# A change to a kernel

A Trainium2 kernel in Tile. Each change is traced through the code before it is run; then its result is given, and at the end why.

## The inputs

From the reference program:

~~~python
D_MODEL = 1024
BATCH = 1
SEQ = 1024
DEPTH = 2
HEAD_DIM = 64
DIFF_HEADS = D_MODEL // (4 * HEAD_DIM)
FOX_HEADS = D_MODEL // (2 * HEAD_DIM)
DIFF_QK = DIFF_HEADS * 2 * HEAD_DIM
DIFF_V = DIFF_HEADS * 2 * HEAD_DIM
FOX_QK = FOX_HEADS * HEAD_DIM
FOX_V = FOX_HEADS * HEAD_DIM
ATTN_IN_SPLIT = (DIFF_QK, DIFF_QK, DIFF_V, FOX_QK, FOX_QK, FOX_V, FOX_HEADS)
ATTN_IN_WIDTH = sum(ATTN_IN_SPLIT)
ATTN_OUT_WIDTH = DIFF_V + FOX_V
Q_BLOCK = 128
FORGET_BIAS_INIT = 3.0
RNN_BLOCK_W = 128
RNN_WIDTH = (4 * D_MODEL // 3) // RNN_BLOCK_W * RNN_BLOCK_W
RNN_BLOCKS = RNN_WIDTH // RNN_BLOCK_W
CONV_WIDTH = 4
RG_C = 8.0
D_FF = 4 * D_MODEL
PLE_DIM = 256
N_ATTN_LAYERS = (DEPTH + 1) // 2
N_REC_LAYERS = DEPTH // 2
NORM_EPS = 1e-6
SUBLN_EPS = 1e-5
kernel_name = "hybrid_diff_fox_rglru_block"
~~~

The reference program's inputs, by name, type and shape:

~~~text
x: float32 [1, 1024, 1024]
p: float32 [2, 1, 1024, 256]
ln_mix_pre: float32 [2, 1024]
ln_mix_post: float32 [2, 1024]
ln_mlp_pre: float32 [2, 1024]
ln_mlp_post: float32 [2, 1024]
mlp_w_up: float32 [2, 1024, 4096]
mlp_w_down: float32 [2, 4096, 1024]
ple_w_proj: float32 [2, 256, 1024]
ple_norm: float32 [2, 1024]
ple_w_gate: float32 [2, 1024, 1024]
attn_w_in: float32 [1, 1024, 3080]
attn_b_forget: float32 [1, 8]
attn_w_out: float32 [1, 1024, 1024]
diff_lambda_q1: float32 [1, 64]
diff_lambda_k1: float32 [1, 64]
diff_lambda_q2: float32 [1, 64]
diff_lambda_k2: float32 [1, 64]
diff_subln: float32 [1, 128]
rec_w_in: float32 [1, 1024, 2560]
rec_conv_w: float32 [1, 4, 1280]
rec_conv_b: float32 [1, 1280]
rec_wx: float32 [1, 10, 128, 128]
rec_bx: float32 [1, 1280]
rec_wa: float32 [1, 10, 128, 128]
rec_ba: float32 [1, 1280]
rec_a_param: float32 [1, 1280]
rec_w_out: float32 [1, 1280, 1024]
~~~

## The kernel

This version passes the check below.

~~~python
import math
from contextlib import ExitStack
import concourse.bass as bass
import concourse.tile as tile
from concourse import bass_utils, mybir
from concourse.masks import make_identity
from concourse._compat import with_exitstack
F32 = mybir.dt.float32
F32R = mybir.dt.float32r
BF16 = mybir.dt.bfloat16
AF = mybir.ActivationFunctionType
ALU = mybir.AluOpType
PSUM = bass.MemoryType.PSUM
DRAM = bass.MemoryType.DRAM
P = 128
S = 1024
D = 1024
NT = S // P
KB = D // P
HD = 64
DH = 4
FH = 8
PD = 256
FF = 4096
RW = 1280
RB = RW // P
EPS = 1e-6
SUB_EPS = 1e-5
LAM_INIT = 0.8 - 0.6 * math.exp(-0.3 * 0)
NEG = -1.0e30
BIG = 3.0e38
WE = 1056
@with_exitstack
def tile_hybrid_trunk(
    ctx: ExitStack,
    tc: tile.TileContext,
    x, p, ln_mix_pre, ln_mix_post, ln_mlp_pre, ln_mlp_post, mlp_w_up, mlp_w_down,
    ple_w_proj, ple_norm, ple_w_gate, attn_w_in, attn_b_forget, attn_w_out,
    diff_lambda_q1, diff_lambda_k1, diff_lambda_q2, diff_lambda_k2, diff_subln,
    rec_w_in, rec_conv_w, rec_conv_b, rec_wx, rec_bx, rec_wa, rec_ba,
    rec_a_param, rec_w_out,
    out,
    stop_after=None,
):
    nc = tc.nc
    def f32(ap):
        return ap.bitcast(F32)
    const = ctx.enter_context(tc.tile_pool(name="const", bufs=1))
    dram = ctx.enter_context(tc.tile_pool(name="dram", bufs=1, space=DRAM))
    upool = ctx.enter_context(tc.tile_pool(name="upool", bufs=1))
    wpool = ctx.enter_context(tc.tile_pool(name="wpool", bufs=3))
    ps = ctx.enter_context(tc.tile_pool(name="ps", bufs=2, space=PSUM))
    ident = const.tile([P, P], F32, name="ident")
    make_identity(nc, ident)
    nhalf = const.tile([P, 1], F32, name="nhalf")
    nc.vector.memset(nhalf, -0.5)
    onesm = const.tile([P, P], F32, name="onesm")
    nc.vector.memset(onesm, 1.0 / P)
    one1 = const.tile([P, 1], F32, name="one1")
    nc.vector.memset(one1, 1.0)
    u_h = [upool.tile([P, KB, 512], F32R, name=f"uh{t}") for t in range(2)]
    u_l = [upool.tile([P, KB, 512], F32R, name=f"ul{t}") for t in range(2)]
    hD = [dram.tile([P, D], F32, name=f"hD{t}") for t in range(NT)]
    eD = [[dram.tile([P, D], F32, name=f"eD{l}_{t}") for t in range(NT)] for l in range(2)]
    def mm_bank(i=0):
        return ps.tile([P, 512], F32, name="mm" if i % 2 == 0 else "tp")
    def split(dst_h, dst_l, src):
        nc.scalar.copy(out=dst_h, in_=src)
        nc.vector.tensor_tensor(out=dst_l, in0=src, in1=f32(dst_h), op=ALU.subtract)
    class W:
        pass
    wslots = [(wpool, "wA", 3)] * 3
    wcount = [0]
    def stage(src, a, n):
        raw = wpool.tile([P, WE], F32, name="wraw", bufs=2)
        pool, tag, nb = wslots[wcount[0] % len(wslots)]
        wcount[0] += 1
        wh = pool.tile([P, WE], F32R, name=tag + "h", bufs=nb)
        wl = pool.tile([P, WE], F32R, name=tag + "l", bufs=nb)
        tot = a * n
        nc.sync.dma_start(out=raw[:, :tot].rearrange("p (a n) -> p a n", n=n), in_=src)
        split(wh[:, :tot], wl[:, :tot], raw[:, :tot])
        w = W()
        w.h = wh[:, :tot].rearrange("p (a n) -> p a n", n=n)
        w.l = wl[:, :tot].rearrange("p (a n) -> p a n", n=n)
        return w
    def stage_k(wap, k0, nk, c0, ncol):
        src = wap[k0 * P:(k0 + nk) * P, c0:c0 + ncol].rearrange("(k q) c -> q k c", q=P)
        return stage(src, nk, ncol)
    def stage_row(wap, r0):
        return stage_k(wap, r0, 1, 0, D)
    def mm3(dst, lh, ll, rh, rl, start, stop):
        nc.tensor.matmul(dst, lh, rh, start=start, stop=False)
        nc.tensor.matmul(dst, lh, rl, start=False, stop=False)
        nc.tensor.matmul(dst, ll, rh, start=False, stop=stop)
    def feat_group(dst, w, th):
        for kb in range(KB):
            mm3(dst, w.h[:, kb, :], w.l[:, kb, :], u_h[th][:, kb, :], u_l[th][:, kb, :],
                kb == 0, kb == KB - 1)
    def tok_group(dst, tb, pick, nkb=KB, lhs=None):
        th, j = divmod(tb, 4)
        sl = slice(j * P, (j + 1) * P)
        for kb in range(nkb):
            if kb < KB:
                lh, ll = u_h[th][:, kb, sl], u_l[th][:, kb, sl]
            else:
                lh, ll = lhs(kb, th, sl)
            rh, rl = pick(kb)
            mm3(dst, lh, ll, rh, rl, kb == 0, kb == nkb - 1)
    def rms(small, junk, src, n=D, eps=EPS):
        ss = small.tile([P, 1], F32, name="ss", bufs=4)
        nc.scalar.activation(out=junk, in_=src, func=AF.Square, accum_out=ss)
        ms = small.tile([P, 1], F32, name="ms", bufs=4)
        nc.gpsimd.tensor_scalar(out=ms, in0=ss, scalar1=1.0 / n, scalar2=eps,
                                op0=ALU.mult, op1=ALU.add)
        rs = small.tile([P, 1], F32, name="rs", bufs=4)
        nc.gpsimd.tensor_tensor(out=rs, in0=ms, in1=nhalf, op=ALU.pow)
        return rs
    def scale_gain(dst, src, rs, g):
        nc.vector.scalar_tensor_tensor(out=dst, in0=src, scalar=rs, in1=g,
                                       op0=ALU.mult, op1=ALU.mult)
    def to_u(tb, n):
        th, j = divmod(tb, 4)
        for hf in range(2):
            tp = ps.tile([P, 512], F32, name="tp")
            for q in range(4):
                kb = hf * 4 + q
                nc.tensor.transpose(tp[:, q * P:(q + 1) * P], n[:, kb * P:(kb + 1) * P], ident)
            dh = u_h[th][:, hf * 4:(hf + 1) * 4, j * P:(j + 1) * P]
            dl = u_l[th][:, hf * 4:(hf + 1) * 4, j * P:(j + 1) * P]
            split(dh, dl, tp.rearrange("p (k t) -> p k t", t=P))
    pend = []
    def to_u_later(tb, n):
        pend.append((tb, n))
    def need_u(tbs):
        todo = [q for q in pend if q[0] in tbs]
        pend[:] = [q for q in pend if q[0] not in tbs]
        for tb, n in todo:
            to_u(tb, n)
    def bcast_row(dst, row):
        nc.sync.dma_start(out=dst, in_=row.broadcast_to(list(dst.shape)))
    def log_sigmoid(dst, z, work, nm):
        shp = list(z.shape)
        def t(n):
            return work.tile(shp, F32, name=f"{nm}_{n}")
        az, e, d, t1, t2, acc = t("az"), t("e"), t("d"), t("t1"), t("t2"), t("acc")
        nc.vector.scalar_tensor_tensor(out=az, in0=z, scalar=-1.0, in1=z, op0=ALU.mult, op1=ALU.max)
        nc.scalar.activation(out=e, in_=az, func=AF.Exp, scale=-1.0)
        nc.vector.tensor_scalar(out=d, in0=e, scalar1=2.0, scalar2=None, op0=ALU.add)
        nc.vector.reciprocal(out=d, in_=d)
        nc.vector.tensor_tensor(out=t1, in0=e, in1=d, op=ALU.mult)
        nc.vector.tensor_tensor(out=t2, in0=t1, in1=t1, op=ALU.mult)
        nc.vector.memset(acc, 1.0 / 17.0)
        for k in range(15, 0, -2):
            nc.vector.tensor_tensor(out=acc, in0=acc, in1=t2, op=ALU.mult)
            nc.vector.tensor_scalar(out=acc, in0=acc, scalar1=1.0 / k, scalar2=None, op0=ALU.add)
        nc.vector.tensor_tensor(out=acc, in0=acc, in1=t1, op=ALU.mult)
        nc.vector.tensor_scalar(out=d, in0=z, scalar1=0.0, scalar2=None, op0=ALU.min)
        nc.vector.scalar_tensor_tensor(out=dst, in0=acc, scalar=-2.0, in1=d, op0=ALU.mult, op1=ALU.add)
    cols = const.tile([P, 81], F32, name="cols")
    lsp = const.tile([P, RB], F32, name="lsp")
    nlsp = const.tile([P, RB], F32, name="nlsp")
    bfg = const.tile([P, FH], F32, name="bfg")
    neglam = const.tile([P, 1], F32, name="neglam")
    CW, CB, BX, BA, AP_, SUB = 0, 40, 50, 60, 70, 80
    def setup_small(work):
        rows = work.tile([81, P], F32, name="rows")
        nc.sync.dma_start(out=rows[0:40, :], in_=rec_conv_w[0].rearrange("j (n q) -> (j n) q", q=P))
        for off, ap in ((CB, rec_conv_b), (BX, rec_bx), (BA, rec_ba), (AP_, rec_a_param)):
            nc.sync.dma_start(out=rows[off:off + RB, :], in_=ap[0].rearrange("(n q) -> n q", q=P))
        nc.sync.dma_start(out=rows[80:81, :], in_=diff_subln)
        tp = ps.tile([P, 512], F32, name="tp")
        nc.tensor.transpose(tp[:, 0:81], rows, ident[0:81, 0:81])
        nc.scalar.copy(out=cols, in_=tp[:, 0:81])
        log_sigmoid(lsp, cols[:, AP_:AP_ + RB], work, "la")
        nc.vector.tensor_scalar(out=lsp, in0=lsp, scalar1=8.0, scalar2=None, op0=ALU.mult)
        nc.vector.tensor_scalar(out=nlsp, in0=lsp, scalar1=-1.0, scalar2=None, op0=ALU.mult)
        nc.vector.tensor_scalar(out=cols[:, SUB:SUB + 1], in0=cols[:, SUB:SUB + 1],
                                scalar1=1.0 - LAM_INIT, scalar2=None, op0=ALU.mult)
        bcast_row(bfg, attn_b_forget)
        lv = work.tile([P, 4, HD], F32, name="lv")
        for i, ap in enumerate((diff_lambda_q1, diff_lambda_k1, diff_lambda_q2, diff_lambda_k2)):
            bcast_row(lv[:, i, :], ap)
        ls = work.tile([P, 2], F32, name="ls")
        pr = work.tile([P, HD], F32, name="pr")
        for i in range(2):
            nc.vector.tensor_tensor_reduce(out=pr, in0=lv[:, 2 * i, :], in1=lv[:, 2 * i + 1, :],
                                           scale=1.0, scalar=0.0, op0=ALU.mult, op1=ALU.add,
                                           accum_out=ls[:, i:i + 1])
        nc.scalar.activation(out=ls, in_=ls, func=AF.Exp)
        nc.vector.tensor_tensor(out=neglam, in0=ls[:, 1:2], in1=ls[:, 0:1], op=ALU.subtract)
        nc.vector.tensor_scalar(out=neglam, in0=neglam, scalar1=-LAM_INIT, scalar2=None, op0=ALU.add)
    def ple_setup(layer, work, pt_tag=("pt", 2), ph_tag="pth_", pl_tag="ptl_", hl_bufs=2, e_tag=("erow", 2)):
        wt, g_ = [], []
        def one(tb):
            if not wt:
                raw = wpool.tile([P, WE], F32, name="wraw", bufs=2)
                g_.append(raw[:, 0:D])
                bcast_row(g_[0], ple_norm[layer:layer + 1, :])
                wt.extend(stage_row(ple_w_proj[layer], r) for r in range(2))
            pt = work.tile([P, PD], F32, name=pt_tag[0], bufs=pt_tag[1])
            nc.sync.dma_start(out=pt, in_=p[layer, 0, tb * P:(tb + 1) * P, :])
            tp = ps.tile([P, 512], F32, name="tp")
            for q in range(2):
                nc.tensor.transpose(tp[:, q * P:(q + 1) * P], pt[:, q * P:(q + 1) * P], ident)
            ph = work.tile([P, PD], F32R, name=ph_tag, bufs=hl_bufs)
            pl = work.tile([P, PD], F32R, name=pl_tag, bufs=hl_bufs)
            split(ph, pl, tp[:, 0:PD])
            acc = ps.tile([P, D], F32, name="sc")
            for nh in range(2):
                cs = slice(nh * 512, (nh + 1) * 512)
                for k in range(2):
                    ks = slice(k * P, (k + 1) * P)
                    mm3(acc[:, cs], ph[:, ks], pl[:, ks], wt[k].h[:, 0, cs], wt[k].l[:, 0, cs],
                        k == 0, k == 1)
            e = work.tile([P, D], F32, name=e_tag[0], bufs=e_tag[1])
            rs = rms(work, e, acc)
            scale_gain(e, acc, rs, g_[0])
            nc.sync.dma_start(out=eD[layer][tb], in_=e)
        return one
    def mixer_attention():
        qD = [dram.tile([P, S], F32, name=f"qD{b}") for b in range(8)]
        kD = [dram.tile([P, S], F32, name=f"kD{b}") for b in range(8)]
        vD = [dram.tile([S, 256], F32, name=f"vD{b}") for b in range(4)]
        oD = [dram.tile([P, S], F32, name=f"oD{b}") for b in range(8)]
        offs = [P * (q * (q + 1)) // 2 for q in range(NT + 1)]
        frD = dram.tile([FH, offs[NT]], F32, name="frD")
        w_in = attn_w_in[0]
        with ExitStack() as cx:
            at = cx.enter_context(tc.tile_pool(name="at", bufs=1))
            zt = at.tile([P, NT, FH], F32, name="zt")
            def feat_tile(c0, dst, scale):
                ws = []
                def group(th):
                    if not ws:
                        ws.append(stage_k(w_in, 0, KB, c0, P))
                    acc = mm_bank()
                    need_u(range(th * 4, th * 4 + 4))
                    feat_group(acc, ws[0], th)
                    st = at.tile([P, 512], F32, name="st", bufs=2)
                    nc.scalar.mul(out=st, in_=acc, mul=scale)
                    nc.sync.dma_start(out=dst[:, th * 512:(th + 1) * 512], in_=st)
                return [lambda th=th: group(th) for th in range(2)]
            def tok_chunk(c0, dst, extra=0):
                n = 256 + extra
                ws = []
                def group(tb):
                    if not ws:
                        ws.extend(stage_k(w_in, 4 * i, 4, c0, n) for i in range(2))
                    acc = mm_bank()
                    need_u([tb])
                    tok_group(acc[:, 0:n], tb,
                              lambda kb: (ws[kb // 4].h[:, kb % 4, :], ws[kb // 4].l[:, kb % 4, :]))
                    st = at.tile([P, 512], F32, name="st", bufs=2)
                    nc.scalar.copy(out=st[:, 0:256], in_=acc[:, 0:256])
                    nc.sync.dma_start(out=dst[tb * P:(tb + 1) * P, :], in_=st[:, 0:256])
                    if extra:
                        nc.vector.tensor_tensor(out=zt[:, tb, :], in0=acc[:, 256:n], in1=bfg, op=ALU.add)
                return [lambda tb=tb: group(tb) for tb in range(NT)]
            def load_dup(src, m):
                d = at.tile([P, S], F32, name="dup", bufs=3)
                for hf in range(2):
                    nc.sync.dma_start(out=d[hf * HD:(hf + 1) * HD, :], in_=src[m * HD:(m + 1) * HD, :])
                return d
            def load_map(blk, m):
                kd = load_dup(kD[blk], m)
                kh = at.tile([P, S], F32R, name="kh", bufs=3)
                kl = at.tile([P, S], F32R, name="kl", bufs=3)
                nc.scalar.copy(out=kh, in_=kd)
                nc.gpsimd.tensor_tensor(out=kl, in0=kd, in1=f32(kh), op=ALU.subtract)
                qd = load_dup(qD[blk], m)
                qs = at.tile([P, S], F32R, name="qs", bufs=3)
                nc.scalar.copy(out=qs, in_=qd)
                nc.gpsimd.tensor_tensor(out=qs[HD:P, :], in0=qd[HD:P, :], in1=f32(qs[HD:P, :]),
                                        op=ALU.subtract)
                return kh, kl, qs
            def load_v(c, c0):
                vr = at.tile([P, NT, P], F32, name="dup", bufs=3)
                nc.sync.dma_start(out=vr, in_=vD[c].rearrange("(k q) e -> q k e", q=P)[:, :, c0:c0 + P])
                return vr
            def softmax(mp, qb, bias):
                kh, kl, qs = mp
                w = (qb + 1) * P
                sps = ps.tile([P, D], F32, name="sc")
                ql = qs[:, qb * P:(qb + 1) * P]
                for c0 in range(0, w, 512):
                    c1 = min(w, c0 + 512)
                    nc.tensor.matmul(sps[:, c0:c1], ql, kh[:, c0:c1], start=True, stop=False)
                    nc.tensor.matmul(sps[:, c0:c1], ql, kl[:, c0:c1], start=False, stop=True)
                sn = at.tile([P, S], F32, name="sn", bufs=5)
                nm = at.tile([P, 1], F32, name="nm", bufs=6)
                nc.vector.tensor_tensor_reduce(out=sn[:, :w], in0=sps[:, :w], in1=bias, scale=-1.0,
                                               scalar=BIG, op0=ALU.add, op1=ALU.min, accum_out=nm)
                z = at.tile([P, 1], F32, name="z", bufs=6)
                nc.scalar.activation(out=sn[:, :w], in_=sn[:, :w], func=AF.Exp, scale=-1.0,
                                     bias=nm, accum_out=z)
                r = at.tile([P, 1], F32, name="r", bufs=6)
                nc.vector.reciprocal(out=r, in_=z)
                return sn, r
            def attend(g, prob, av, terms):
                def turn(i):
                    tp = ps.tile([P, 512], F32, name="tp")
                    n = 512 if i < g else 384
                    blocks = [(2 * i, 0, 0), (2 * i, 1, 1), (2 * i + 1, 0, 2), (2 * i + 1, 1, 3)]
                    if i == g:
                        blocks = [(2 * i, 0, 0), (2 * i, 1, 1), (2 * i + 1, 1, 2)]
                    for kb, j, pos in blocks:
                        nc.tensor.transpose(tp[:, pos * P:(pos + 1) * P],
                                            prob[j][:, kb * P:(kb + 1) * P], ident)
                    th = at.tile([P, 512], F32R, name="pth", bufs=3)
                    tl = at.tile([P, 512], F32R, name="ptl", bufs=3)
                    split(th[:, :n], tl[:, :n], tp[:, :n])
                    return th, tl
                def product(i, pt):
                    for kk in range(2):
                        kb = 2 * i + kk
                        full = not (i == g and kk == 1)
                        rc = slice(kk * 256, kk * 256 + (256 if full else P))
                        oc = slice(0, 256) if full else slice(P, 256)
                        for t, (lh, which) in enumerate(terms):
                            nc.tensor.matmul(av[:, oc], lh[:, kb, :], pt[which][:, rc],
                                             start=(kb == 0 and t == 0),
                                             stop=(kb == 2 * g + 1 and t == len(terms) - 1))
                prev = turn(0)
                for i in range(1, g + 1):
                    cur = turn(i)
                    product(i - 1, prev)
                    prev = cur
                product(g, prev)
            class Diff:
                def __init__(self, h):
                    self.h = h
                def load(self):
                    h = self.h
                    self.bias = at.tile([P, S], F32, name="bias", bufs=2)
                    slope = 2.0 ** (-8.0 * (h + 1) / DH)
                    nc.gpsimd.iota(self.bias, pattern=[[1, S]], base=-(S - P), channel_multiplier=-1,
                                   allow_small_or_imprecise_dtypes=True)
                    nc.vector.tensor_scalar(out=self.bias, in0=self.bias, scalar1=slope, scalar2=None,
                                            op0=ALU.mult)
                    nc.gpsimd.affine_select(out=self.bias, in_=self.bias, pattern=[[-1, S]],
                                            compare_op=ALU.is_ge, fill=NEG, base=S - P,
                                            channel_multiplier=1)
                    self.mp = [load_map(h, m) for m in range(2)]
                    vr = load_v(h // 2, (h % 2) * P)
                    self.vh = at.tile([P, NT, P], F32R, name="vh")
                    self.vl = at.tile([P, NT, P], F32R, name="vl")
                    split(self.vh, self.vl, vr)
                def scores(self, g):
                    prob = []
                    for j in range(2):
                        qb = 2 * g + j
                        w = (qb + 1) * P
                        b = self.bias[:, S - w:S]
                        p0, r0 = softmax(self.mp[0], qb, b)
                        p1, r1 = softmax(self.mp[1], qb, b)
                        c1 = at.tile([P, 1], F32, name="c1", bufs=4)
                        nc.vector.tensor_tensor(out=c1, in0=r1, in1=neglam, op=ALU.mult)
                        nc.scalar.mul(out=p0[:, :w], in_=p0[:, :w], mul=r0)
                        nc.vector.scalar_tensor_tensor(out=p0[:, :w], in0=p1[:, :w], scalar=c1,
                                                       in1=p0[:, :w], op0=ALU.mult, op1=ALU.add)
                        prob.append(p0)
                    return prob
                def values(self, g, prob):
                    h = self.h
                    av = mm_bank()[:, 0:256]
                    attend(g, prob, av, [(self.vh, 0), (self.vh, 1), (self.vl, 0)])
                    o = at.tile([P, 256], F32, name="ot", bufs=2)
                    nc.scalar.copy(out=o, in_=av)
                    def norm():
                        tq = ps.tile([P, 512], F32, name="tp")
                        for j in range(2):
                            nc.tensor.transpose(tq[:, j * P:(j + 1) * P], o[:, j * P:(j + 1) * P], ident)
                        oq = at.tile([P, 256], F32, name="oq", bufs=2)
                        for j in range(2):
                            js = slice(j * P, (j + 1) * P)
                            rs = rms(at, oq[:, js], tq[:, js], n=P, eps=SUB_EPS)
                            nc.vector.tensor_scalar(out=oq[:, js], in0=tq[:, js], scalar1=rs, scalar2=None,
                                                    op0=ALU.mult)
                        def back():
                            tb_ = ps.tile([P, 512], F32, name="tp")
                            for j in range(2):
                                nc.tensor.transpose(tb_[:, j * P:(j + 1) * P], oq[:, j * P:(j + 1) * P], ident)
                            of = at.tile([P, 256], F32, name="of", bufs=2)
                            nc.scalar.mul(out=of, in_=tb_[:, 0:256], mul=cols[:, SUB:SUB + 1])
                            nc.sync.dma_start(out=oD[h][:, g * 256:(g + 1) * 256], in_=of)
                        later.append(back)
                    later.append(norm)
            class Fox:
                def __init__(self, h, direct):
                    self.h, self.direct = h, direct
                def load(self):
                    pr, s = divmod(self.h, 2)
                    self.pr, self.s = pr, s
                    self.mn, self.lw = ((slice(0, HD), slice(HD, P)) if s == 0 else
                                        (slice(HD, P), slice(0, HD)))
                    self.mp = load_map(4 + pr, s)
                    vr = load_v(2 + pr // 2, (pr % 2) * P)
                    self.vs = at.tile([P, NT, P], F32R, name="vh" if s == 0 else "vl")
                    split(self.vs[:, :, self.mn], self.vs[:, :, self.lw], vr[:, :, s * HD:(s + 1) * HD])
                def scores(self, g):
                    prob = []
                    for j in range(2):
                        qb = 2 * g + j
                        w = (qb + 1) * P
                        b = at.tile([P, S], F32, name="bias", bufs=2)
                        nc.sync.dma_start(out=b[:, :w],
                                          in_=frD[self.h:self.h + 1, offs[qb]:offs[qb] + w].broadcast_to([P, w]))
                        nc.gpsimd.affine_select(out=b[:, w - P:w], in_=b[:, w - P:w], pattern=[[-1, P]],
                                                compare_op=ALU.is_ge, fill=NEG, base=0,
                                                channel_multiplier=1)
                        pq, r = softmax(self.mp, qb, b[:, :w])
                        nc.vector.tensor_scalar(out=pq[:, :w], in0=pq[:, :w], scalar1=r, scalar2=None,
                                                op0=ALU.mult)
                        prob.append(pq)
                    return prob
                def values(self, g, prob):
                    mn, lw = self.mn, self.lw
                    av = mm_bank()[:, 0:256]
                    attend(g, prob, av, [(self.vs, 0), (self.vs, 1)])
                    tmp = at.tile([P, 256], F32, name="ot", bufs=2)
                    nc.scalar.copy(out=tmp[mn, :], in_=av[lw, :])
                    o = at.tile([P, 256], F32, name="of", bufs=2)
                    nc.vector.tensor_tensor(out=o[mn, :], in0=av[mn, :], in1=tmp[mn, :], op=ALU.add)
                    if self.direct:
                        th, cc = divmod(g, 2)
                        cs = slice(cc * 256, (cc + 1) * 256)
                        split(u_h[th][mn, 4 + self.pr, cs], u_l[th][mn, 4 + self.pr, cs], o[mn, :])
                    else:
                        nc.sync.dma_start(out=oD[4 + self.pr][mn, g * 256:(g + 1) * 256], in_=o[mn, :])
            def forget_bias():
                lf = at.tile([P, NT, FH], F32, name="lf")
                log_sigmoid(lf, zt, at, "lf")
                fr = at.tile([P, S], F32, name="dup", bufs=3)
                tp = ps.tile([P, D], F32, name="sc")
                for tb in range(NT):
                    nc.tensor.transpose(tp[0:FH, tb * P:(tb + 1) * P], lf[:, tb, :], ident)
                nc.scalar.copy(out=fr[0:FH, :], in_=tp[0:FH, :])
                cum = at.tile([P, S], F32, name="dup", bufs=3)
                nc.vector.tensor_tensor_scan(out=cum[0:FH, :], data0=one1[0:FH, :].to_broadcast([FH, S]),
                                             data1=fr[0:FH, :], initial=0.0, op0=ALU.mult, op1=ALU.add)
                for qb in range(NT):
                    w = (qb + 1) * P
                    rel = at.tile([P, S], F32, name="sn", bufs=5)
                    nc.vector.tensor_scalar(out=rel[0:FH, :w], in0=cum[0:FH, :w], scalar1=-1.0,
                                            scalar2=cum[0:FH, qb * P:qb * P + 1], op0=ALU.mult, op1=ALU.add)
                    nc.sync.dma_start(out=frD[:, offs[qb]:offs[qb] + w], in_=rel[0:FH, :w])
            def reload():
                for b in (0, 1, 2, 3, 6, 7, 4):
                    t = at.tile([P, S], F32, name="dup", bufs=3)
                    nc.sync.dma_start(out=t, in_=oD[b])
                    for th in range(2):
                        cs = slice(th * 512, (th + 1) * 512)
                        split(u_h[th][:, b, :], u_l[th][:, b, :], t[:, cs])
            def feats(blk):
                c = blk * P if blk < 4 else 1536 + (blk - 4) * P
                return feat_tile(c, qD[blk], HD ** -0.5), feat_tile(c + 512, kD[blk], 1.0)
            order = [0, 1, 2, 3, 6, 7, 4, 5]
            heads = {b: [Diff(b)] if b < 4 else [Fox(2 * (b - 4) + s, b == 5) for s in range(2)]
                     for b in order}
            vchunk = {0: (1024, 0, 0), 2: (1280, 1, 0), 6: (2816, 3, FH), 4: (2560, 2, 0)}
            def block_work(blk):
                q, k = feats(blk)
                w = q + k
                if blk in vchunk:
                    c0, i, ex = vchunk[blk]
                    v = tok_chunk(c0, vD[i], extra=ex)
                    w = (v + [forget_bias] + w) if ex else (w + v)
                return w
            q, k = feats(0)
            c0, i, ex = vchunk[0]
            for f in [q[0], k[0], q[1], k[1]] + tok_chunk(c0, vD[i]):
                f()
            ple = ple_setup(0, at, ("st", 2), "pth", "ptl", 3, ("dup", 3))
            work_of = {b: block_work(order[n + 1]) if n + 1 < len(order) else
                       [lambda tb=tb: ple(tb) for tb in range(NT)] for n, b in enumerate(order)}
            units = [(b, hd, g) for b in order for hd in heads[b] for g in range(4)]
            left = {b: len([1 for u in units if u[0] == b]) for b in order}
            later = []
            loaded = set()
            def ensure(hd):
                if id(hd) not in loaded:
                    loaded.add(id(hd))
                    hd.load()
            ensure(units[0][1])
            probs = {0: units[0][1].scores(0)}
            for i, (blk, hd, g) in enumerate(units):
                work = work_of[blk]
                def fill(frac):
                    k = math.ceil(len(work) / max(1, left[blk] - 1) * frac)
                    for _ in range(min(k, len(work))):
                        work.pop(0)()
                if left[blk] == 1:
                    fill(1e9)
                if i + 1 < len(units):
                    _, nhd, ng = units[i + 1]
                    ensure(nhd)
                    probs[i + 1] = nhd.scores(ng)
                fill(0.5)
                run, later[:] = later[:], []
                for f in run:
                    f()
                hd.values(g, probs.pop(i))
                fill(1.0)
                left[blk] -= 1
                if blk == 5 and left[blk] == 7:
                    reload()
    def mixer_recurrent(hyD):
        w_in = rec_w_in[0]
        HALO = 3
        with ExitStack() as cx:
            rp = cx.enter_context(tc.tile_pool(name="rp", bufs=1))
            g1 = ple_setup(1, rp)
            def col(off, n):
                return cols[:, off + n:off + n + 1]
            for c in range(RB // 2):
                blks = (2 * c, 2 * c + 1)
                ys, xcs, xhs, gxs, gas, a_s = {}, {}, {}, {}, {}, {}
                wxr = {n: stage_k(w_in, 0, KB, RW + n * P, P) for n in blks}
                xrs = {n: rp.tile([P, HALO + S], F32, name="xr", bufs=2) for n in blks}
                order = [(n, th) for th in range(2) for n in blks] if c == 0 else \
                        [(n, th) for n in blks for th in range(2)]
                for n, th in order:
                    if th == 0:
                        nc.vector.memset(xrs[n][:, 0:HALO], 0.0)
                    need_u(range(th * 4, th * 4 + 4))
                    acc = mm_bank(th)
                    feat_group(acc, wxr[n], th)
                    nc.scalar.copy(out=xrs[n][:, HALO + th * 512:HALO + (th + 1) * 512], in_=acc)
                for n in blks:
                    xr = xrs[n]
                    xc = rp.tile([P, S], F32, name="xc", bufs=2)
                    nc.scalar.activation(out=xc, in_=xr[:, HALO:HALO + S], func=AF.Identity,
                                         scale=col(CW + 3 * RB, n), bias=col(CB, n))
                    for j in range(3):
                        nc.vector.scalar_tensor_tensor(out=xc, in0=xr[:, j:j + S], scalar=col(CW + j * RB, n),
                                                       in1=xc, op0=ALU.mult, op1=ALU.add)
                    xcs[n] = xc
                    xh = rp.tile([P, S], F32R, name="xh", bufs=2)
                    xl = rp.tile([P, S], F32R, name="xl", bufs=2)
                    split(xh, xl, xc)
                    xhs[n] = (xh, xl)
                for n in blks:
                    w = stage_k(w_in, 0, KB, n * P, P)
                    y = rp.tile([P, S], F32, name="y", bufs=3)
                    for th in range(2):
                        acc = mm_bank(th)
                        feat_group(acc, w, th)
                        nc.scalar.activation(out=y[:, th * 512:(th + 1) * 512], in_=acc,
                                             func=AF.Gelu_apprx_tanh)
                    ys[n] = y
                    wg = wpool.tile([P, WE], F32, name="wraw", bufs=2)
                    nc.sync.dma_start(out=wg[:, 0:P], in_=rec_wx[0, n])
                    nc.sync.dma_start(out=wg[:, P:2 * P], in_=rec_wa[0, n])
                    wgh = rp.tile([P, 2 * P], F32R, name="wgh", bufs=2)
                    wgl = rp.tile([P, 2 * P], F32R, name="wgl", bufs=2)
                    split(wgh, wgl, wg[:, 0:2 * P])
                    gx = rp.tile([P, S], F32, name="gx", bufs=3)
                    ga = rp.tile([P, S], F32, name="ga", bufs=2)
                    xh, xl = xhs[n]
                    for i, (dst, boff) in enumerate(((gx, BX), (ga, BA))):
                        acc = ps.tile([P, D], F32, name="sc")
                        ks = slice(i * P, (i + 1) * P)
                        for th in range(2):
                            cs = slice(th * 512, (th + 1) * 512)
                            mm3(acc[:, cs], wgh[:, ks], wgl[:, ks], xh[:, cs], xl[:, cs], True, True)
                        nc.scalar.activation(out=dst, in_=acc, func=AF.Sigmoid, bias=col(boff, n))
                    gxs[n], gas[n] = gx, ga
                for n in blks:
                    a = rp.tile([P, S], F32, name="a", bufs=2)
                    nc.scalar.activation(out=a, in_=gas[n], func=AF.Exp, scale=lsp[:, n:n + 1])
                    nc.scalar.activation(out=gas[n], in_=gas[n], func=AF.Tanh, scale=nlsp[:, n:n + 1])
                    a_s[n] = a
                    m2 = rp.tile([P, S], F32, name="m2", bufs=1)
                    nc.scalar.activation(out=m2, in_=a, func=AF.Square)
                    nc.vector.scalar_tensor_tensor(out=gas[n], in0=m2, scalar=1.0, in1=gas[n],
                                                   op0=ALU.add, op1=ALU.mult)
                    nc.vector.tensor_tensor(out=gxs[n], in0=gxs[n], in1=xcs[n], op=ALU.mult)
                for n in blks:
                    nc.scalar.activation(out=gas[n], in_=gas[n], func=AF.Sqrt)
                    nc.vector.memset(gas[n][:, 0:1], 1.0)
                    nc.vector.tensor_tensor(out=gxs[n], in0=gxs[n], in1=gas[n], op=ALU.mult)
                    hs = rp.tile([P, S], F32, name="hs", bufs=2)
                    nc.vector.tensor_tensor_scan(out=hs, data0=a_s[n], data1=gxs[n], initial=0.0,
                                                 op0=ALU.mult, op1=ALU.add)
                    nc.vector.tensor_tensor(out=hs, in0=hs, in1=ys[n], op=ALU.mult)
                    nc.sync.dma_start(out=hyD[n], in_=hs)
            for tb in range(NT):
                g1(tb)
    class Main:
        def __init__(self, mp):
            self.mp = mp
            self.acc = [mp.tile([P, D], F32, name=f"acc{t}") for t in range(NT)]
            wslots.extend([(mp, "wB", 2)] * 2)
        def gain(self, row):
            g = self.mp.tile([P, D], F32, name="gain", bufs=2)
            bcast_row(g, row)
            return g
        def hrow(self, src=None):
            t = self.mp.tile([P, D], F32, name="hrow", bufs=4)
            if src is not None:
                nc.sync.dma_start(out=t, in_=src)
            return t
        def post(self, tb, g, src):
            h = self.hrow(src)
            junk = self.mp.tile([P, 512], F32, name="r", bufs=2).bitcast(BF16)
            a = self.acc[tb]
            rs = rms(self.mp, junk, a)
            scale_gain(a, a, rs, g)
            nc.vector.tensor_tensor(out=h, in0=h, in1=a, op=ALU.add)
            return h
        def pre(self, tb, g, h):
            a = self.acc[tb]
            rs = rms(self.mp, a, h)
            scale_gain(a, h, rs, g)
            to_u_later(tb, a)
        def tok_product(self, wap, nkb, evac, lhs=None):
            for nh in range(2):
                w = [stage_k(wap, 2 * i, 2, nh * 512, 512) for i in range(nkb // 2)]
                for tb in range(NT):
                    acc = mm_bank(tb)
                    if nh == 0:
                        need_u([tb])
                    tok_group(acc, tb, lambda kb: (w[kb // 2].h[:, kb % 2, :], w[kb // 2].l[:, kb % 2, :]),
                              nkb, lhs)
                    if nh == 1:
                        need_u(range(0, tb - 1))
                    evac(tb, nh, acc)
        def mlp(self, layer, done):
            NSC = FF // 512
            for c in range(NSC):
                hid, ws = {}, {}
                order = [(fb, th) for fb in range(4) for th in range(2)]
                if c == 0:
                    order = [(0, 0), (1, 0), (0, 1), (1, 1)] + order[4:]
                for fb, th in order:
                    if fb not in ws:
                        ws[fb] = stage_k(mlp_w_up[layer], 0, KB, c * 512 + fb * P, P)
                    if c == 0:
                        need_u(range(th * 4, th * 4 + 4))
                    acc = mm_bank(th)
                    feat_group(acc, ws[fb], th)
                    r = self.mp.tile([P, 512], F32, name="r", bufs=2)
                    hh = self.mp.tile([P, 512], F32R, name="hh", bufs=8)
                    hl = self.mp.tile([P, 512], F32R, name="hl", bufs=8)
                    nc.scalar.activation(out=r, in_=acc, func=AF.Relu)
                    nc.scalar.activation(out=hh, in_=r, func=AF.Square)
                    nc.vector.tensor_tensor(out=acc, in0=r, in1=r, op=ALU.mult)
                    nc.vector.tensor_tensor(out=hl, in0=acc, in1=f32(hh), op=ALU.subtract)
                    hid[fb, th] = (hh, hl)
                wd = [stage_row(mlp_w_down[layer], c * 4 + k) for k in range(4)]
                for tb in range(NT):
                    th, j = divmod(tb, 4)
                    sl = slice(j * P, (j + 1) * P)
                    acc = ps.tile([P, D], F32, name="sc")
                    for nh in range(2):
                        cs = slice(nh * 512, (nh + 1) * 512)
                        for k in range(4):
                            hh, hl = hid[k, th]
                            mm3(acc[:, cs], hh[:, sl], hl[:, sl], wd[k].h[:, 0, cs], wd[k].l[:, 0, cs],
                                k == 0, k == 3)
                    if c == 0:
                        nc.vector.tensor_copy(out=self.acc[tb], in_=acc)
                    else:
                        nc.vector.tensor_tensor(out=self.acc[tb], in0=acc, in1=self.acc[tb], op=ALU.add)
                    if c == NSC - 1:
                        need_u(range(0, tb - 1))
                        done(tb)
        def mlp_and_ple(self, layer, last):
            g1 = self.gain(ln_mlp_post[layer:layer + 1, :])
            def after_mlp(tb):
                h = self.post(tb, g1, hD[tb])
                nc.sync.dma_start(out=hD[tb], in_=h)
                to_u_later(tb, h)
            self.mlp(layer, after_mlp)
            g2 = None if last else self.gain(ln_mix_pre[layer + 1:layer + 2, :])
            def gate(tb, nh, acc):
                cs = slice(nh * 512, (nh + 1) * 512)
                a = self.acc[tb]
                e = self.mp.tile([P, 512], F32, name="hh", bufs=8)
                h = self.mp.tile([P, 512], F32, name="hl", bufs=8)
                nc.sync.dma_start(out=e, in_=eD[layer][tb][:, cs])
                nc.sync.dma_start(out=h, in_=hD[tb][:, cs])
                sg = self.mp.tile([P, 512], F32, name="r", bufs=2)
                nc.scalar.activation(out=sg, in_=acc, func=AF.Sigmoid)
                nc.vector.tensor_tensor(out=e, in0=e, in1=sg, op=ALU.mult)
                nc.vector.tensor_tensor(out=a[:, cs], in0=h, in1=e, op=ALU.add)
                if last:
                    nc.sync.dma_start(out=out[0, tb * P:(tb + 1) * P, cs], in_=a[:, cs])
                elif nh == 1:
                    nc.sync.dma_start(out=hD[tb], in_=a)
                    n = self.hrow()
                    rs = rms(self.mp, n, a)
                    scale_gain(n, a, rs, g2)
                    to_u_later(tb, n)
            self.tok_product(ple_w_gate[layer], KB, gate)
        def mix_out(self, layer, wap, nkb, src, lhs=None):
            g1 = self.gain(ln_mix_post[layer:layer + 1, :])
            g2 = self.gain(ln_mlp_pre[layer:layer + 1, :])
            def after(tb, nh, acc):
                nc.scalar.copy(out=self.acc[tb][:, nh * 512:(nh + 1) * 512], in_=acc)
                if nh == 1:
                    h = self.post(tb, g1, src(tb))
                    nc.sync.dma_start(out=hD[tb], in_=h)
                    self.pre(tb, g2, h)
            self.tok_product(wap, nkb, after, lhs=lhs)
    with tc.tile_pool(name="start", bufs=1) as sp:
        g = sp.tile([P, D], F32, name="g0")
        xts = [sp.tile([P, D], F32, name=f"xt{t}") for t in range(NT)]
        for tb in range(NT):
            nc.sync.dma_start(out=xts[tb], in_=x[0, tb * P:(tb + 1) * P, :])
            if tb == 0:
                bcast_row(g, ln_mix_pre[0:1, :])
        for tb in range(NT):
            n = sp.tile([P, D], F32, name="xn", bufs=3)
            rs = rms(sp, n, xts[tb])
            scale_gain(n, xts[tb], rs, g)
            to_u(tb, n)
        setup_small(sp)
    mixer_attention()
    with tc.tile_pool(name="main0", bufs=1) as mp:
        m = Main(mp)
        m.mix_out(0, attn_w_out[0], KB, lambda tb: x[0, tb * P:(tb + 1) * P, :])
        m.mlp_and_ple(0, False)
        del wslots[3:]
    hyD = [dram.tile([P, S], F32, name=f"hyD{n}") for n in range(RB)]
    mixer_recurrent(hyD)
    with tc.tile_pool(name="main1", bufs=1) as mp:
        m = Main(mp)
        extra = {}
        for n in range(RB):
            t = m.hrow(hyD[n])
            for th in range(2):
                cs = slice(th * 512, (th + 1) * 512)
                if n < KB:
                    split(u_h[th][:, n, :], u_l[th][:, n, :], t[:, cs])
                else:
                    hh = mp.tile([P, 512], F32R, name="hh", bufs=8)
                    hl = mp.tile([P, 512], F32R, name="hl", bufs=8)
                    split(hh, hl, t[:, cs])
                    extra[n, th] = (hh, hl)
        m.mix_out(1, rec_w_out[0], RB, lambda tb: hD[tb],
                  lhs=lambda kb, th, sl: (extra[kb, th][0][:, sl], extra[kb, th][1][:, sl]))
        m.mlp_and_ple(1, True)
_INS = ['x', 'p', 'ln_mix_pre', 'ln_mix_post', 'ln_mlp_pre', 'ln_mlp_post', 'mlp_w_up', 'mlp_w_down',
        'ple_w_proj', 'ple_norm', 'ple_w_gate', 'attn_w_in', 'attn_b_forget', 'attn_w_out',
        'diff_lambda_q1', 'diff_lambda_k1', 'diff_lambda_q2', 'diff_lambda_k2', 'diff_subln',
        'rec_w_in', 'rec_conv_w', 'rec_conv_b', 'rec_wx', 'rec_bx', 'rec_wa', 'rec_ba',
        'rec_a_param', 'rec_w_out']
_OUTS = [((1, 1024, 1024), 'float32')]
def kernel(**inputs):
    import numpy as _np
    import concourse.bacc as _bacc
    import concourse.tile as _tile
    from concourse import mybir as _mybir
    from concourse.bass_utils import run_bass_kernel_spmd as _run
    nc = _bacc.Bacc("TRN2", target_bir_lowering=False, num_devices=1)
    arrays, args = {}, []
    for name in _INS:
        a = _np.ascontiguousarray(inputs[name])
        arrays[f"in_{name}_dram"] = a
        args.append(nc.dram_tensor(f"in_{name}_dram", a.shape, _mybir.dt.from_np(a.dtype), kind="ExternalInput").ap())
    for i, (shape, dtype) in enumerate(_OUTS):
        dt = _mybir.dt.from_np(_np.dtype(dtype))
        args.append(nc.dram_tensor(f"out_{i}_dram", shape, dt, kind="ExternalOutput").ap())
    with _tile.TileContext(nc) as tc:
        tile_hybrid_trunk(tc, *args)
    r = _run(nc, [arrays], core_ids=[0])
    got = tuple(r.results[0][f"out_{i}_dram"] for i in range(len(_OUTS)))
    return got[0]
~~~

## The check

Each version is built for the chip and then run in the instruction-level simulator with its race detector on. The run must end, and the outputs must be finite and agree with the reference within bounds. A version can fail by a data race, a semaphore race, a deadlock, NaN or inf, wrong values, a read of memory that it has not written, or a refusal by the build. The simulator fills memory that was never written with NaN and refuses most reads of bytes that still belong to an earlier tile. Tile gives a tile its slot at its first write; tiles of one tag take their slots in the order in which the code first writes them, while other ready work may be reordered; a deadlock over slots is found when the kernel is built.

## Change 1, to the kernel above

~~~diff
--- before.py
+++ after.py
@@ -328,8 +328,8 @@
                     prev = cur
                 product(g, prev)
             class Diff:
-                def __init__(self, h):
-                    self.h = h
+                def __init__(self, h, direct):
+                    self.h, self.direct = h, direct
                 def load(self):
                     h = self.h
                     self.bias = at.tile([P, S], F32, name="bias", bufs=2)
@@ -381,14 +381,23 @@
                             tb_ = ps.tile([P, 512], F32, name="tp")
                             for j in range(2):
                                 nc.tensor.transpose(tb_[:, j * P:(j + 1) * P], oq[:, j * P:(j + 1) * P], ident)
-                            of = at.tile([P, 256], F32, name="of", bufs=2)
-                            nc.scalar.mul(out=of, in_=tb_[:, 0:256], mul=cols[:, SUB:SUB + 1])
-                            nc.sync.dma_start(out=oD[h][:, g * 256:(g + 1) * 256], in_=of)
+                            sub = cols[:, SUB:SUB + 1]
+                            if self.direct:
+                                th, cc = divmod(g, 2)
+                                cs = slice(cc * 256, (cc + 1) * 256)
+                                dh, dl = u_h[th][:, h, cs], u_l[th][:, h, cs]
+                                nc.scalar.mul(out=dh, in_=tb_[:, 0:256], mul=sub)
+                                nc.vector.scalar_tensor_tensor(out=dl, in0=tb_[:, 0:256], scalar=sub, in1=f32(dh),
+                                                               op0=ALU.mult, op1=ALU.subtract)
+                            else:
+                                of = at.tile([P, 256], F32, name="of", bufs=2)
+                                nc.scalar.mul(out=of, in_=tb_[:, 0:256], mul=sub)
+                                nc.sync.dma_start(out=oD[h][:, g * 256:(g + 1) * 256], in_=of)
                         later.append(back)
                     later.append(norm)
             class Fox:
-                def __init__(self, h, direct):
-                    self.h, self.direct = h, direct
+                def __init__(self, h):
+                    self.h = h
                 def load(self):
                     pr, s = divmod(self.h, 2)
                     self.pr, self.s = pr, s
@@ -422,12 +431,7 @@
                     nc.scalar.copy(out=tmp[mn, :], in_=av[lw, :])
                     o = at.tile([P, 256], F32, name="of", bufs=2)
                     nc.vector.tensor_tensor(out=o[mn, :], in0=av[mn, :], in1=tmp[mn, :], op=ALU.add)
-                    if self.direct:
-                        th, cc = divmod(g, 2)
-                        cs = slice(cc * 256, (cc + 1) * 256)
-                        split(u_h[th][mn, 4 + self.pr, cs], u_l[th][mn, 4 + self.pr, cs], o[mn, :])
-                    else:
-                        nc.sync.dma_start(out=oD[4 + self.pr][mn, g * 256:(g + 1) * 256], in_=o[mn, :])
+                    nc.sync.dma_start(out=oD[4 + self.pr][mn, g * 256:(g + 1) * 256], in_=o[mn, :])
             def forget_bias():
                 lf = at.tile([P, NT, FH], F32, name="lf")
                 log_sigmoid(lf, zt, at, "lf")
@@ -446,7 +450,7 @@
                                             scalar2=cum[0:FH, qb * P:qb * P + 1], op0=ALU.mult, op1=ALU.add)
                     nc.sync.dma_start(out=frD[:, offs[qb]:offs[qb] + w], in_=rel[0:FH, :w])
             def reload():
-                for b in (0, 1, 2, 3, 6, 7, 4):
+                for b in (4, 5, 6, 7, 0, 1, 2):
                     t = at.tile([P, S], F32, name="dup", bufs=3)
                     nc.sync.dma_start(out=t, in_=oD[b])
                     for th in range(2):
@@ -455,21 +459,21 @@
             def feats(blk):
                 c = blk * P if blk < 4 else 1536 + (blk - 4) * P
                 return feat_tile(c, qD[blk], HD ** -0.5), feat_tile(c + 512, kD[blk], 1.0)
-            order = [0, 1, 2, 3, 6, 7, 4, 5]
-            heads = {b: [Diff(b)] if b < 4 else [Fox(2 * (b - 4) + s, b == 5) for s in range(2)]
+            order = [6, 7, 4, 5, 0, 1, 2, 3]
+            heads = {b: [Diff(b, b == 3)] if b < 4 else [Fox(2 * (b - 4) + s) for s in range(2)]
                      for b in order}
-            vchunk = {0: (1024, 0, 0), 2: (1280, 1, 0), 6: (2816, 3, FH), 4: (2560, 2, 0)}
+            vchunk = {6: (2816, 3, FH), 4: (2560, 2, 0), 0: (1024, 0, 0), 2: (1280, 1, 0)}
             def block_work(blk):
                 q, k = feats(blk)
                 w = q + k
                 if blk in vchunk:
                     c0, i, ex = vchunk[blk]
-                    v = tok_chunk(c0, vD[i], extra=ex)
-                    w = (v + [forget_bias] + w) if ex else (w + v)
+                    w = w + tok_chunk(c0, vD[i], extra=ex)
                 return w
-            q, k = feats(0)
-            c0, i, ex = vchunk[0]
-            for f in [q[0], k[0], q[1], k[1]] + tok_chunk(c0, vD[i]):
+            q, k = feats(6)
+            c0, i, ex = vchunk[6]
+            v = tok_chunk(c0, vD[i], extra=ex)
+            for f in v + [forget_bias] + q + k:
                 f()
             ple = ple_setup(0, at, ("st", 2), "pth", "ptl", 3, ("dup", 3))
             work_of = {b: block_work(order[n + 1]) if n + 1 < len(order) else
@@ -503,8 +507,12 @@
                 hd.values(g, probs.pop(i))
                 fill(1.0)
                 left[blk] -= 1
-                if blk == 5 and left[blk] == 7:
+                if blk == 3 and left[blk] == 3:
                     reload()
+            for _ in range(2):
+                run, later[:] = later[:], []
+                for f in run:
+                    f()
     def mixer_recurrent(hyD):
         w_in = rec_w_in[0]
         HALO = 3
@@ -763,7 +771,7 @@
     for i, (shape, dtype) in enumerate(_OUTS):
         dt = _mybir.dt.from_np(_np.dtype(dtype))
         args.append(nc.dram_tensor(f"out_{i}_dram", shape, dt, kind="ExternalOutput").ap())
-    with _tile.TileContext(nc) as tc:
+    with _tile.TileContext(nc, schedule_with_timeline_sim=True) as tc:
         tile_hybrid_trunk(tc, *args)
     r = _run(nc, [arrays], core_ids=[0])
     got = tuple(r.results[0][f"out_{i}_dram"] for i in range(len(_OUTS)))
~~~

### Trace

1. Hunks in order.
   - `Diff.__init__` gains `direct`.
   - `back()` gains a branch that writes `u_h[th][:, h, cs]` and `u_l[th][:, h, cs]` straight from PSUM tag `tp`. The other branch keeps tag `of` and `oD[h]`.
   - `Fox` loses `direct` and always stores to `oD[4 + self.pr]`.
   - `reload` now loops over `(4, 5, 6, 7, 0, 1, 2)`, tag `dup`.
   - `order` becomes `[6, 7, 4, 5, 0, 1, 2, 3]`. `vchunk` keeps the same entries in a new order, and `block_work` no longer places `forget_bias`.
   - The prologue runs block 6's v chunk, `forget_bias`, q and k.
   - The reload trigger becomes `blk == 3 and left[blk] == 3`, followed by a two-pass drain of `later`.
   - `TileContext` gets `schedule_with_timeline_sim=True`.

2. Are the operands of the direct branch legal? `nc.scalar.mul(out=dh, in_=tb_[:, 0:256], mul=sub)` reads PSUM and writes a [P, 256] fp32r SBUF slice. The vector instruction has `in0` in PSUM, `in1=f32(dh)` in SBUF, and a [P, 1] SBUF scalar. The Trainium skill allows VectorE at most one tensor input from PSUM, and only `in0` is in PSUM. The value is `tb_*sub - dh`, the low part. For g = 0..3, `divmod(g, 2)` gives th 0,0,1,1 and columns 0:256, 256:512, 0:256, 256:512, so block 3 of u is covered. Legal and complete.

3. Does the prologue supply what the first Fox heads read? `tok_chunk(2816, vD[3], extra=8)` writes `zt[:, tb, :]` for tb 0..7 from columns 256:264, with `bfg` written earlier in `setup_small`. `forget_bias` then reads `zt` and stores every `frD` segment. q and k fill `qD[6]`, `kD[6]`. Fox head 4 has pr = 2, so `load_v(2 + 2 // 2, ...)` reads `vD[3]`. All are written beforehand.

4. Are the later blocks' inputs in time? Work under block 7 is `block_work(4)`: q, k and `vD[2]`, used by pr 0 and 1. Under block 5 comes block 0 with `vD[0]`, and under block 1 comes block 2 with `vD[1]`. At the last unit `if left[blk] == 1: fill(1e9)` empties the list before `ensure(nhd)`. Sources precede their readers.

5. Could slots lock at the switch from Fox to Diff 0? At unit (5, second head, 3) the load needs two slots each of `kh`, `kl`, `qs`. The running Fox map holds one of three, so two are free once the previous head's readers finish. Tags `vh` and `vl` have one slot. `vl` is still held by the running Fox head until its `values`, which comes later in the code. Meanwhile `vr` holds one `dup` slot. That `values` uses `mm`, `tp`, `pth`, `ptl`, `ot`, `of` and the already computed `prob`. It needs neither `dup` nor Diff's V, so no cycle closes. `bias` has two slots; the Fox biases are released after their softmax, and each Diff keeps one.

6. Does `reload` overwrite u while features still need it? Block 3's features run as work under block 2, finished by the flush at unit (2,3). Work under block 3 is `ple`, which reads `p`, not u. No feature read follows `reload`.

7. Is every `oD` row block complete when `reload` reads it? The Fox stores sit directly in `values`, so blocks 4..7 are complete. The Diff stores are deferred twice: `later.append(norm)` in `values`, then `later.append(back)` inside `norm`. Each unit runs `run, later[:] = later[:], []`, executes `run`, and then calls `hd.values`.
   - Unit (2,2): its `values` appends norm(2,2).
   - Unit (2,3): run contains back(2,1) and norm(2,2). norm(2,2) appends back(2,2), and `values` appends norm(2,3).
   - Unit (3,0): run is [back(2,2), norm(2,3)]. back(2,2) stores `oD[2][:, 512:768]`. norm(2,3) appends back(2,3). `values(0)` appends norm(3,0). So `later` = [back(2,3), norm(3,0)].
   - End of unit (3,0): `left[3]` goes from 4 to 3, and `if blk == 3 and left[blk] == 3: reload()` fires.
   - Unit (3,1): only here does back(2,3) issue the store of `oD[2][:, 768:1024]`.

8. Does any other line write those columns first? `oD[2]` is written only by `nc.sync.dma_start(out=oD[h][:, g * 256:(g + 1) * 256], in_=of)` with h = 2, and columns 768:1024 only with g = 3. `reload`'s last trip does `nc.sync.dma_start(out=t, in_=oD[2])` on all 1024 columns. The drain loop comes after the unit loop and does not help.

9. Could dependency tracking turn the order round? In traced order the load is the reader and the store a later writer, so an edge, if drawn, makes the store wait for the load. It cannot delay a load until a write traced after it. 256 columns of a DRAM tile are therefore read before anything wrote them. They go into `t`, then `split` puts them in `u_h[1][:, 2, 256:512]` and `u_l[1]`, and the output projection reads them for tokens 768..1023.

10. Do blocks 0 and 1 share the fault? back(1,3) runs in unit (2,1), long before. The same holds for block 0. Only block 2's last quarter is short by one unit. In the earlier order the last Diff block was followed by whole Fox blocks, so the two-unit delay was covered.

11. Does the final drain suffice? After unit (3,3), `later` = [back(3,2), norm(3,3)]. Pass one runs both and appends back(3,3); pass two runs it. Two passes are enough. The code does not show what `schedule_with_timeline_sim` does, so nothing is rested on it.

12. Weighing: operands, slots and the first block's data close. The read in step 7 is fixed by trace order and does not depend on timing. It is a read of never-written DRAM columns; NaN downstream is only its consequence. The forecast is failure by an unwritten read at `reload` of `oD[2]`.

Verdict before the run: it reads memory that it has not written, or goes out of bounds (chance of passing: 3 in 100).

### Result

The version produced NaN or inf.

~~~text
NonfiniteError: oD2_391 has 32768 nan elements, 25%
~~~

## Trying a fix

Step 7 found this fault. The message names `oD2`; its 32768 NaN elements are 128 rows by columns 768:1024, the quarter that `back` stores for g = 3 in unit (3,1). `reload` must follow that unit, so its trigger needs the next lower count.

~~~diff
--- before.py
+++ after.py
@@ -508,5 +508,5 @@
                 fill(1.0)
                 left[blk] -= 1
-                if blk == 3 and left[blk] == 3:
+                if blk == 3 and left[blk] == 2:
                     reload()
             for _ in range(2):
~~~

`left[3]` becomes 2 after unit (3,1), whose `run` holds back(2,3), so all four quarters of `oD[2]` are stored before the load is traced. Block 3 is not reloaded, and no feature product reads u afterwards. The `dup` tiles of `reload` still interleave with those of `ple`, each released after its own use. The remaining risk is a second fault in the new head order or under the changed scheduling option. Chance of passing: 88 in 100.

The patched version passed the check.

The run confirms that tracing `reload` one unit later suffices; the patched version was not run on a chip. The patch cures the fault and keeps the whole change, but `reload` loses its place before unit (3,1). "its trigger needs the next lower count" is too strict: `left[blk] == 1` would also follow the store. Another place to mend is a flush of `later` just before `reload` at count 3. The scheduling option was not tested alone.

## Why change 1 failed

The deciding rule is that Tile tracks accesses in the order in which the code makes them: an access traced later can wait for an earlier one, but a load cannot wait for a store traced after it.

A chip would be harmed: by the code's order `u_h[1]` and `u_l[1]`, block 2, columns 256:512 would get whatever that DRAM held, and nothing reloads them (not run). The passing kernel was protected because Fox blocks 6, 7 and 4 ran between Diff 3 and its `reload`.

The trace in hindsight. The forecast was right about the unwritten read itself; the message reports that read as NaN in the tensor. Step 7 decided it, and steps 8 and 9 closed the escape: no other writer, no backward edge. Step 10's claim that only block 2's last quarter is short holds too.

The patched version's pass is consistent with step 5's finding of no slot cycle and with step 11's two drain passes.

To carry over. When blocks are reordered around a deferred-work list, count the units between a producer's `values` and its last deferred store, and check that a bulk reload is traced after that store, especially for the block just before the trigger.
